# A change to a kernel

A Trainium2 kernel in Tile for eight cores. Each change is traced through the code before it is run; then its result is given, and at the end why.

## The inputs

From the reference program:

~~~python
D_MODEL = 1024
BATCH = 1
SEQ = 256
DEPTH = 2
HEAD_DIM = 64
N_MIX_HEADS = 12
SWA_KV_HEADS = 3
SWA_WINDOW = 128
DIL_GROUPS = ((128, 1), (512, 4), (2048, 16))
DIL_HEADS = 4
MAX_DIL = 16
N_MEM = 256
MEM_HEADS = 4
BLOCK = 128
N_BUCKETS = 32
MAX_DISTANCE = 2048
D_FF = 3584
N_EXPERTS = 8
TOP_K = 2
EPS = 1e-5
NEG = -1e30
SWA_IN = N_MIX_HEADS * HEAD_DIM + 2 * SWA_KV_HEADS * HEAD_DIM + MEM_HEADS * HEAD_DIM
DIL_IN = len(DIL_GROUPS) * 3 * DIL_HEADS * HEAD_DIM + MEM_HEADS * HEAD_DIM
SWA_CAT = N_MIX_HEADS * HEAD_DIM + MEM_HEADS * HEAD_DIM
DIL_CAT = DIL_HEADS * HEAD_DIM + MEM_HEADS * HEAD_DIM
kernel_name = "hybrid_swa_sink_dilated_moe_trunk"
_drawn_inputs = setup_float32
def setup_float32(seed: int = 0) -> dict:
    key = jax.random.key(0)
    ks = iter(jax.random.split(key, 32))
    f32 = jnp.float32
    n_even, n_odd = (DEPTH + 1) // 2, DEPTH // 2
    def nrm(shape, scale):
        return jax.random.normal(next(ks), shape, f32) * scale
    def gain(shape):
        return 1.0 + nrm(shape, 0.02)
    d = D_MODEL
    return {
        "x": nrm((BATCH, SEQ, d), 1.0),
        "mem": nrm((BATCH, N_MEM, d), 1.0),
        "rel_bias_table": nrm((N_BUCKETS, N_MIX_HEADS), 0.2),
        "mem_norm": gain((d,)),
        "norm_mix": gain((DEPTH, d)),
        "norm_ffn": gain((DEPTH, d)),
        "final_norm": gain((d,)),
        "swa_w_in": nrm((n_even, d, SWA_IN), d ** -0.5),
        "swa_sinks": nrm((n_even, N_MIX_HEADS), 0.5),
        "swa_w_mem_kv": nrm((n_even, d, 2 * MEM_HEADS * HEAD_DIM), d ** -0.5),
        "swa_w_out": nrm((n_even, SWA_CAT, d), SWA_CAT ** -0.5),
        "dil_w_in": nrm((n_odd, d, DIL_IN), d ** -0.5),
        "dil_w_mem_kv": nrm((n_odd, d, 2 * MEM_HEADS * HEAD_DIM), d ** -0.5),
        "dil_w_out": nrm((n_odd, DIL_CAT, d), DIL_CAT ** -0.5),
        "ffn_gate": nrm((n_even, d, D_FF), d ** -0.5),
        "ffn_up": nrm((n_even, d, D_FF), d ** -0.5),
        "ffn_down": nrm((n_even, D_FF, d), D_FF ** -0.5),
        "router": nrm((n_odd, d, N_EXPERTS), d ** -0.5),
        "moe_gate": nrm((n_odd, N_EXPERTS, d, D_FF), d ** -0.5),
        "moe_up": nrm((n_odd, N_EXPERTS, d, D_FF), d ** -0.5),
        "moe_down": nrm((n_odd, N_EXPERTS, D_FF, d), D_FF ** -0.5),
    }
def setup_float32(seed=0):
    import zlib
    import numpy as np
    out = dict(_drawn_inputs(seed))
    spreads = {}
    factors = {'mem_norm': 6.672,
     'norm_mix': 5.164,
     'final_norm': 7.513,
     'swa_sinks': 6.37,
     'norm_ffn': 3.579}
    for name, (base, spread) in spreads.items():
        noise = np.random.default_rng([zlib.crc32(name.encode()), seed]).standard_normal(out[name].shape)
        drawn = base * np.exp(spread * noise) if base else spread * noise
        out[name] = __import__('jax').numpy.asarray(drawn.astype(out[name].dtype))
    for name, factor in factors.items():
        out[name] = (out[name] * factor).astype(out[name].dtype)
    return out
def setup_inputs():
    return {k: jnp.asarray(v).astype(jnp.bfloat16) for k, v in setup_float32(0).items()}
~~~

## The kernel

This version passes the check below. Parts that the changes do not touch are left out, as marked.

~~~python
import math
import numpy as np
import concourse.bass as bass
import concourse.tile as tile
from concourse import mybir
BF = mybir.dt.bfloat16
H = mybir.dt.float16
F32 = mybir.dt.float32
I32 = mybir.dt.int32
ACT = mybir.ActivationFunctionType
ALU = mybir.AluOpType
AX = mybir.AxisListType
NEG = -1e30
EPS = 1e-5
D = 1024
S = 256
FF = 3584
C8 = ("core_a", "core_b", "hbm")
def input_shard_spec():
    return {
        "swa_w_out": (None, None, C8),
        "dil_w_out": (None, None, C8),
        "ffn_gate": (None, None, C8),
        "ffn_up": (None, None, C8),
        "ffn_down": (None, C8, None),
        "moe_gate": (None, C8, None, None),
        "moe_up": (None, C8, None, None),
        "moe_down": (None, C8, None, None),
    }
def t5_bucket_np(d):
    d = np.maximum(np.asarray(d), 0)
    ratio = np.maximum(d, 1).astype(np.float32) / np.float32(16)
    large = 16 + (np.log(ratio) / np.float32(math.log(2048 / 16)) * np.float32(16)).astype(np.int32)
    return np.where(d < 16, d, np.minimum(large, 31))
# ... lines 35 to 51 left out
def kernel(tc: tile.TileContext, ins: dict, outs: list) -> None:
    import ml_dtypes
    nc = tc.nc
    G = [list(range(8))]
    bf16 = ml_dtypes.bfloat16
    A = {k: v for k, v in ins.items()}
# ... lines 58 to 79 left out
    with ExitStack() as es:
        pers = es.enter_context(tc.sbuf_pool(name="pers", bufs=1))
        wk = es.enter_context(tc.sbuf_pool(name="wk", bufs=1))
# ... lines 83 to 86 left out
        def T(pool, shape, dt=BF, name=None, **k):
            return pool.tile(shape, dt, name=name, **k)
        def kload(dst, src, eng=None):
            (eng or nc.sync).dma_start(out=dst, in_=src)
        def sload(dst, src):
            for i in range(2):
                kload(dst[:, 4 * i : 4 * i + 4], src[:, 4 * i : 4 * i + 4])
        es.enter_context(tc.manual_schedule())
        xm = T(big, [128, 4, D], name="xm", tag="S0")
        def tload(i, src):
            for t in range(2):
                kload(xm[:, i + t], src.rearrange("(t p) d -> p t d", p=128)[:, t])
# ... lines 99 to 110 left out
        identf_t = T(pers, [128, 128], F32, name="identf")
        identh_t = T(pers, [128, 128], H, name="identh")
        iota_t = T(pers, [128, 256], H, name="iota")
        identf, identh, iota = identf_t[:], identh_t[:], iota_t[:]
        def fill(n):
            ps = pp.tile([128, 256], F32, name="fill", tag="pp")
            for _ in range(n):
                nc.tensor.matmul(ps[:], zero[:, 0:128], zero[:, 0:256], start=True, stop=True, skip_group_check=True)
        scr = T(pers, [128, 2], F32, name="scr")
        nc.vector.tensor_copy(scr[:, 0:1], zero[:, bass.ds(dv_b * 128, 1)])
        wps = pp.tile([128, 256], F32, name="fill", tag="pp")
# ... lines 122 to 180 left out
        MG, MU, MD = [], [], []
        tags = ["S%d" % i for i in (10, 11, 12, 13, 14, 15, 16, 17, 0, 1, 2, 3, 4, 5, 6, 7, 8, 9, 10, 11, 12)]
        def load_chunk(n):
            if n < 14:
                lst, src, nm, i = (MG, mg, "MG", n // 2) if n % 2 == 0 else (MU, mu, "MU", n // 2)
                t_ = T(big, [128, 8, 512], name="%s%d" % (nm, i), tag=tags[n])
                for k in range(8):
                    kload(t_[:, k], src[:, k, i * 512 : i * 512 + 512])
            else:
                i = n - 14
                lst = MD
                t_ = T(big, [128, 16, 256], name="MD%d" % i, tag=tags[n])
                for b in range(0, 16, 2):
                    q, k = divmod(16 * i + b, 28)
                    w = 1 if (i, b) == (6, 14) else 2
                    for c in range(0, 2, w):
                        kload(t_[:, b + c : b + c + w], md[:, k + c : k + c + w, q * 256 : q * 256 + 256])
            lst.append(t_)
# ... lines 199 to 214 left out
        evA = evZ[:, :, 0:128].bitcast(H)
        evB = evZ[:, :, 0:128].bitcast(BF)
        evP = T(wk, [128, 8, 128], F32, name="evP")
        evO = evP[:].bitcast(H)
        evS = [T(wk, [128, 8, 2], F32, name="evS%d" % i) for i in range(2)]
        evS4 = T(wk, [128, 8, 6], F32, name="evS4")
# ... lines 221 to 224 left out
        cc = es.enter_context(tc.collective(replica_groups=G, shared_outs=[t[:] for t in shared], sems=14))
        semi = iter(cc.sems)
        def bcast(dst, src, pat, rearr=False):
            s = next(semi)
            kw = {"rearrange": pat} if rearr else {"repeat": pat}
            inc = cc.remote_dma_broadcast_einops(dst, src, remote_sem=s, **kw)
            return lambda: cc.wait_inc(s, inc, acquire=[dst])
# ... lines 232 to 243 left out
        gps_ = pp.tile([128, 16], F32, name="gps0", tag="pp")
# ... lines 245 to 248 left out
        nc.vector.tensor_copy(identf, ident)
        nc.vector.tensor_copy(identh, ident)
        ssrc = A["swa_sinks"].rearrange("o (g f) -> o g f", f=4)[:, :, bass.ds(gq_p, 1)].rearrange("o g f -> o (g f)")
        kload(sinkb[:, 0:3], ssrc.to_broadcast([128, 3]), nc.gpsimd)
        nc.gpsimd.memset(Wkm[:, :, 0, :], 0.0)
        nc.gpsimd.memset(biasT[:, :, 3, :], 0.0)
        nc.gpsimd.memset(Wkm[:, :, 2, :], 0.0)
        def act_table(func):
            nc.scalar.activation(junk[:], zero[:, 0:1], func)
        junk = T(pers, [128, 1], F32, name="junk")
        act_table(ACT.Exp)
        def prep_evac(hh, src, gcol, ks):
            for k in ks:
                ps = pp.tile([128, 256], BF, name="tp", tag="pp")
                for t in range(2):
                    nc.tensor.transpose(ps[:, t * 128 : t * 128 + 128], src[:, t, k * 128 : k * 128 + 128], ident)
                nc.scalar.activation(hh[:, 0, k, :], ps[:], ACT.Copy, scale=gcol[:, k : k + 1])
                nc.vector.scalar_tensor_tensor(hh[:, 1, k, :], ps[:], gcol[:, k : k + 1], hh[:, 0, k, :], ALU.mult, ALU.subtract)
        sqt = T(early, [128, D], name="sq", tag="sq")
        def square(src, t, ss):
            nc.scalar.activation(sqt[:], src[:, t, :], ACT.Square, scale=1.0 / 32, accum_out=ss[:, t : t + 1])
        def rstd(ss_ap, nm, eps=True):
            rcol = T(pers, [128, 2], F32, name=nm + "rc")
            if eps:
                nc.vector.tensor_scalar(rcol[:], ss_ap, EPS, None, ALU.add)
            nc.gpsimd.tensor_tensor(rcol[:], rcol[:] if eps else ss_ap, mhalf[:], ALU.pow)
            return rcol
        def rowb(rcol, nm):
            ps = pp.tile([128, 2, 128], F32, name="rb", tag="pp")
            for t in range(2):
                nc.tensor.matmul(ps[:, t, :], rcol[:, t : t + 1].to_broadcast([128, 128]), identf, start=True, stop=True, skip_group_check=True)
            Rb = T(pers, [128, 256], F32, name=nm + "Rb", tag="Rb", bufs=2)
            nc.vector.tensor_copy(Rb[:], ps[:].rearrange("p t q -> p (t q)"))
            return Rb
        def clear(ps, n):
            nc.tensor.matmul(ps, ident, zero[:, 0:n], start=True, stop=False, skip_group_check=True)
        def proj_banks(two):
            o = {}
            for nm, w in (("k", 256), ("q", 128), ("v", 192)):
                if not two and nm != "v":
                    o[nm] = [pp.tile([128, w], F32, name="%sps%d" % (nm, j), tag="pp")[:] for j in range(2)]
                    continue
                o[nm] = pp.tile([128, 2, w], F32, name=nm + "ps", tag="pp")
                if two and nm != "v":
                    clear(o[nm][:].rearrange("p j c -> p (j c)"), 2 * w)
            return o
        def row(o, j):
            return o[j] if isinstance(o, list) else o[:, j]
# ... lines 297 to 309 left out
        def evac_k(l, o, Rb):
            for j in range(2):
                n = 128 if j == 0 else 64
                nc.vector.tensor_tensor(kT[l][0:n, j, :], row(o["k"], j)[0:n], Rb[0:n, :], ALU.mult)
        def evac_q(l, o, Rb):
            for j in range(2):
                for h in range(2):
                    r = slice(64 * h, 64 * h + 64)
                    nc.vector.scalar_tensor_tensor(qT[l][r, 2 * j + h, :], row(o["q"], j)[r], 0.125, Rb[r, bass.ds(dv_b * 128, 128)], ALU.mult, ALU.mult)
        def evac_v(l, o, rcol):
            for t in range(2):
                src = o["v"][:, t].rearrange("p (g e) -> p g e", g=3)
                if l:
                    nc.scalar.activation(Vp[l][:, t, 0:3, 0:64], src, ACT.Copy, scale=rcol[:, t : t + 1])
                    continue
                src = src.rearrange("p g (e h) -> p h g e", h=2)
                for h in range(2):
                    nc.scalar.activation(Vp0[h][:, t, 0:480].rearrange("p (g c) -> p g c", g=3)[:, :, 0:32], src[:, h], ACT.Copy, scale=rcol[:, t : t + 1])
        class Mixer:
            def __init__(self, l):
                self.l = l
                self.S = [pp.tile([128, 2, 256], F32, name="S%d" % j, tag="pp") for j in range(2)]
                self.mx, self.ng, self.den, self.sk = (T(early, [128, 4], F32, name="%s%d" % (n, l)) for n in ("mx", "ng", "den", "sk"))
                self.P = T(early, [128, 4, 256], H, name="P%d" % l, tag="P")
                self.dgs = T(early, [128, 4, 128], H, name="dgs%d" % l, tag="dgs")
                self.PT = T(early, [128, 4, 2, 128], H, name="PT%d" % l, tag="PT")
                self.oT = T(early, [128, 2 - l, 128], H, name="oT%d" % l, tag="oT")
            def scores(self, j):
                l = self.l
                nc.tensor.matmul(self.S[j][:].rearrange("p h k -> p (h k)"), flip, biasT[:, l, 2 * j : 2 * j + 2, :].rearrange("p h k -> p (h k)"), start=True, stop=False, skip_group_check=True)
                for h in range(2):
                    nc.tensor.matmul(self.S[j][:, h, :], qT[l][:, 2 * j + h, :], kT[l][:, j, :], start=False, stop=True, skip_group_check=True)
            def maxes(self, j):
                c = slice(2 * j, 2 * j + 2)
                nc.vector.tensor_reduce(self.mx[:, c], self.S[j][:], AX.X, ALU.max)
                if self.l == 0:
                    nc.vector.scalar_tensor_tensor(self.ng[:, c], self.mx[:, c], -1.0, nsink[:, c], ALU.mult, ALU.min)
                    nc.vector.tensor_tensor(self.sk[:, c], sinkb[:, c], self.ng[:, c], ALU.add)
            def exps(self, j):
                for u in (2 * j, 2 * j + 1):
                    nc.scalar.activation(self.P[:, u, :], self.S[j][:, u % 2, :], ACT.Exp, bias=self.ng[:, u : u + 1], accum_out=self.den[:, u : u + 1])
                    if self.l == 0 and u % 2 == 0:
                        c = slice(2 * j, 2 * j + 2)
                        nc.scalar.activation(self.sk[:, c], self.sk[:, c], ACT.Exp)
            def norm(self, j):
                c = slice(2 * j, 2 * j + 2)
                nc.vector.tensor_tensor(self.den[:, c], self.den[:, c], self.sk[:, c], ALU.add)
                nc.vector.reciprocal(self.den[:, c], self.den[:, c])
                for u in (2 * j, 2 * j + 1):
                    nc.vector.tensor_scalar(self.dgs[:, u], identh, self.den[:, u : u + 1], None, ALU.mult)
            def transp(self, u):
                ps = pp.tile([128, 2, 128], F32, name="ptp", tag="pp")
                for t in range(2):
                    nc.tensor.matmul(ps[:, t, :], self.P[:, u, t * 128 : t * 128 + 128], self.dgs[:, u if self.l == 0 or u == 3 else 0], start=True, stop=True, skip_group_check=True)
                if u % 2 == 0:
                    nc.vector.tensor_copy(self.PT[:, u], ps[:])
                else:
                    nc.scalar.copy(self.PT[:, u], ps[:])
            def av0(self, ps, units):
                for h in range(2):
                    for u in units:
                        for t in range(2):
                            nc.tensor.matmul(ps[h][:], Vp0[h][:, t, u * 128 : u * 128 + 128], self.PT[:, u, t, :], start=(u == 0 and t == 0), stop=(u == 3 and t == 1), skip_group_check=True)
            def av(self, j, units):
                l = 1
                ps = pp.tile([128, 128], F32, name="ops", tag="pp")
                mm = [(u, t) for u in units for t in range(2)]
                for i, (u, t) in enumerate(mm):
                    st = u * 128 if u < 3 else u * 128 - 64
                    nc.tensor.matmul(ps[:], Vp[l][:, t].rearrange("p u e -> p (u e)")[:, st : st + 128], self.PT[:, u, t, :], start=(i == 0), stop=(i == len(mm) - 1))
                nc.vector.tensor_copy(self.oT[:, j, :], ps[:])
# ... lines 381 to 392 left out
        bps = pp.tile([6, 512], F32, name="bps", tag="pp")
# ... lines 394 to 397 left out
        def bias_load(l):
            for g in range(3):
                b = brow[3 * l + g : 3 * l + g + 1, 128:384]
                src = bass.AP(tensor=b.tensor, offset=b.offset, ap=[list(b.ap[0]), [1, 128], [1, 256]])
                kload(biasT[:, l, g, :], src, nc.gpsimd)
# ... lines 403 to 421 left out
        oh8 = T(pers, [128, 8], F32, name="oh8")
        kload(oh8[:], e8_d[bass.ds(gq, 1), :].to_broadcast([128, 8]), nc.gpsimd)
        rowf = T(early, [1, 128], name="rowf")
        fsrc = A["final_norm"].rearrange("(q s e) -> s q e", q=4, s=8)[bass.ds(gq, 1)]
        kload(rowf[:].rearrange("p (q e) -> p q e", q=4), fsrc, nc.gpsimd)
        def mem_k(ps, l, parts, last):
            for i in parts:
                for k in range(8):
                    nc.tensor.matmul(ps[:], Wkm[:, k, 2 * l : 2 * l + 2, :].rearrange("p g e -> p (g e)"), mT[:, i, k, :], start=(k == 0 and i == 0), stop=(k == 7 and i == last))
# ... lines 431 to 435 left out
        km = pp.tile([128, 256], F32, name="kmps", tag="pp")
# ... lines 437 to 439 left out
        def mem_v(t):
            ps = pp.tile([128, 128], F32, name="vmps", tag="pp")
            for k in range(8):
                nc.tensor.matmul(ps[:], mT[:, 0, k, t * 128 : t * 128 + 128], Wvm[:, k].rearrange("p l e -> p (l e)"), start=(k == 0), stop=(k == 7))
            src = ps[:, 0:64].rearrange("p (e h) -> p h e", h=2)
            for h in range(2):
                nc.scalar.activation(Vp0[h][:, t, 480:512], src[:, h], ACT.Copy, scale=rm[:, t : t + 1])
            vps.append(ps)
# ... lines 448 to 460 left out
        ops = [pp.tile([128, 128], F32, name="ops", tag="pp") for _ in range(2)]
# ... lines 462 to 464 left out
        nc.scalar.copy(m0.oT[:, 1], ops[1][:])
        w_o0 = bcast(evO, m0.oT[:].rearrange("p j q -> p (j q)"), "R p c -> S p R c")
        act_table(ACT.Silu)
        for t in range(2):
            nc.scalar.activation(vm[:, t, 1, :], vps[t][:, 64:128], ACT.Copy, scale=rm[:, t : t + 1])
        km = pp.tile([128, 256], F32, name="kmps", tag="pp")
        mem_k(km, 1, (0,), 0)
        nc.vector.tensor_tensor(kT[1][64:128, 1, :], km[64:128, :], Rm[64:128, :], ALU.mult)
        hres = pres.tile([128, 256], F32, name="hres")
# ... lines 474 to 477 left out
        gps_ = pp.tile([128, 139], F32, name="gps1", tag="pp")
# ... lines 479 to 482 left out
        nc.vector.tensor_copy(gcols[:], gps_[:, 0:11])
        gfin = T(pers, [128, 128], name="gfin")
        nc.vector.tensor_copy(gfin[:], gps_[:, 11:139])
        rtf = T(pers, [128, 8], F32, name="rtf")
        nc.gpsimd.tensor_copy(rtf[:], rt[:])
# ... lines 488 to 495 left out
        fill(8)
        ev = evO.rearrange("p (q b) (j s) -> p j q b s", b=2, j=2)
        w_o0()
        for j in range(2):
            for q in range(4):
                nc.tensor.matmul(hres[:].rearrange("p (b s) -> p b s", b=2), Wo0[:, q, j, :], ev[:, j, q], start=False, stop=(j == 1 and q == 3), skip_group_check=True)
        def send_h(gcol, evs, nm):
# ... lines 503 to 506 left out
            ps = pp.tile([128, 2], F32, name="ssp", tag="pp")
# ... lines 508 to 510 left out
            nc.vector.tensor_scalar(st[:], ps[:], EPS / 8, None, ALU.add)
            w_s = bcast(evs[:], st[:], "R p c -> S p R c")
            w_h = bcast(evA, hg[:], "R p c -> S p R c")
            fill(14)
            def stats():
                w_s()
                ss = T(pers, [128, 2], F32, name=nm + "ss")
                nc.vector.tensor_reduce(ss[:], evs[:].rearrange("p r c -> p c r"), AX.X, ALU.add)
                return rstd(ss[:], nm, eps=False)
# ... lines 520 to 524 left out
        def gate_up(j):
            n = 2 if j < 3 else 1
            pss = [pp.tile([128, 256], F32, name="gu_f", tag="pp") for _ in range(n)]
            for w, ps in enumerate(pss):
                for k in range(8):
                    W = Wgu[k // 4][:, k % 4]
                    lhs = W[:, w * 512 + j * 128 : w * 512 + j * 128 + 128] if j < 3 else W[:, 384:512]
                    nc.tensor.matmul(ps[:], lhs, evA[:, k, :], start=(k == 0), stop=(k == 7))
            return (pss[0], pss[1], 128, 0) if j < 3 else (pss[0], pss[0], 64, 64)
        def swiglu(j, gp, up, n, o):
            gs = T(wk, [128, 256], F32, name="gs", tag="gs", bufs=2)
            nc.vector.tensor_tensor(gs[0:n], gp[0:n], R1[0:n, :], ALU.mult)
            sg = T(wk, [128, 256], F32, name="sg", tag="sg", bufs=2)
            nc.scalar.activation(sg[0:n], gs[0:n], ACT.Silu)
            us = T(wk, [128, 256], F32, name="us", tag="us", bufs=2)
            nc.vector.tensor_tensor(us[0:n], up[o : o + n], sg[0:n], ALU.mult)
            (nc.gpsimd if j != 2 else nc.vector).tensor_tensor(acts[0:n, j], us[0:n], R1[0:n, :], ALU.mult)
        for j in (3, 0, 1, 2):
            swiglu(j, *gate_up(j))
        act_table(ACT.Exp)
        yf = T(wk, [128, 8, 256], H, name="yf", tag="yf")
        dps = [pp.tile([128, 2, 256], F32, name="dps", tag="pp") for _ in range(4)]
        for j in (3, 0, 1):
            n = 64 if j == 3 else 128
            for r in range(8):
                nc.tensor.matmul(dps[r // 2][:, r % 2, :], Wd[0:n, j, r * 128 : r * 128 + 128], acts[0:n, j], start=(j == 3 and r % 2 == 0), stop=False, skip_group_check=True)
        for r in range(8):
            nc.tensor.matmul(dps[r // 2][:, r % 2, :], Wd[:, 2, r * 128 : r * 128 + 128], acts[:, 2], start=False, stop=True, skip_group_check=True)
            if r % 2:
                if r % 4 == 1:
                    nc.vector.tensor_copy(yf[:, r - 1 : r + 1], dps[r // 2][:])
                else:
                    nc.scalar.copy(yf[:, r - 1 : r + 1], dps[r // 2][:])
        w_y = bcast(evO, yf[:], "R p S c -> S p R c", rearr=True)
        for n in range(13, 16):
            load_chunk(n)
        fill(20)
        w_y()
        for r in range(8):
            nc.tensor.matmul(hres[:], identh, evO[:, r], start=False, stop=(r == 7), skip_group_check=True)
        w_h, stats = send_h(gff[:, 2:3], evS[1], "d")
        r2 = stats()
        R2 = rowb(r2, "d")
        w_h()
        o1 = proj_banks(False)
        proj(o1, "k", evA, Wk1)
        evac_k(1, o1, R2)
        proj(o1, "q", evA, Wq1)
        evac_q(1, o1, R2)
        m1 = Mixer(1)
        for j in range(2):
            m1.scores(j)
            m1.maxes(j)
        proj(o1, "v", evA, Wv1)
        m3 = T(early, [128, 1], F32, name="m3")
        nc.vector.tensor_reduce(m3[:], m1.mx[:, 0:3], AX.X, ALU.max)
        nc.vector.tensor_scalar(m1.ng[:, 0:3], m3[:].to_broadcast([128, 3]), -1.0, None, ALU.mult)
        nc.vector.tensor_scalar(m1.ng[:, 3:4], m1.mx[:, 3:4], -1.0, None, ALU.mult)
        nc.scalar.activation(m1.P[:, 0:2].rearrange("p u k -> p (u k)"), m1.S[0][:].rearrange("p u k -> p (u k)"), ACT.Exp, bias=m1.ng[:, 0:1], accum_out=m1.den[:, 0:1])
        for u in (2, 3):
            nc.scalar.activation(m1.P[:, u], m1.S[1][:, u - 2], ACT.Exp, bias=m1.ng[:, u : u + 1], accum_out=m1.den[:, u : u + 1])
        evac_v(1, o1, r2)
        fill(6)
        nc.vector.tensor_tensor(m3[:], m1.den[:, 0:1], m1.den[:, 2:3], ALU.add)
        nc.vector.reciprocal(m3[:], m3[:])
        nc.vector.tensor_scalar(m1.dgs[:, 0], identh, m3[:], None, ALU.mult)
        nc.vector.reciprocal(m1.den[:, 3:4], m1.den[:, 3:4])
        nc.vector.tensor_scalar(m1.dgs[:, 3], identh, m1.den[:, 3:4], None, ALU.mult)
        for u in range(4):
            m1.transp(u)
        m1.av(0, range(4))
        act_table(ACT.Silu)
        ev1 = evO[:, :, 0:128]
        w_o1 = bcast(ev1, m1.oT[:, 0, :], "R p c -> S p R c")
        gus = [pp.tile([128, 2, 256], F32, name="gu%d" % i, tag="pp") for i in range(3)]
        sgs = [T(early, [128, 256], F32, name="sgm%d" % i, tag=("kT1", "qT1", "kmT0")[i]) for i in range(3)]
        for i in range(3):
            nc.tensor.matmul(gus[i][:].rearrange("p w n -> p (w n)"), ident, zero[:], start=True, stop=True, skip_group_check=True)
            nc.gpsimd.memset(sgs[i][:], 0.0)
        ys = [T(early, [128, 2, 512], name="ys%d" % i) for i in range(2)]
        nc.gpsimd.memset(ys[1][:], 0.0)
        fill(16)
        w_o1()
        ev = ev1.rearrange("p (q b) s -> p q b s", b=2)
        for q in range(4):
            nc.tensor.matmul(hres[:].rearrange("p (b s) -> p b s", b=2), Wo1[:, q, :], ev[:, q], start=False, stop=(q == 3), skip_group_check=True)
        hsb = T(wk, [128, 256], F32, name="hsb", tag="us", bufs=2)
        nc.vector.tensor_copy(hsb[:], hres[:])
        hgf = T(wk, [128, 256], F32, name="hgf", tag="gs", bufs=2)
        nc.vector.tensor_scalar(hgf[:], hsb[:], gff[:, 1:2], None, ALU.mult)
        sq = T(wk, [128, 256], name="hsq", tag="hsq")
        nc.scalar.activation(sq[:], hsb[:], ACT.Square, scale=1.0 / 32)
        hg = T(wk, [128, 256], H, name="hg", tag="hg", bufs=2)
        nc.vector.tensor_copy(hg[:], hsb[:])
        ps = pp.tile([128, 2, 9], F32, name="ssp", tag="pp")
        for t in range(2):
            c = slice(t * 128, t * 128 + 128)
            nc.tensor.matmul(ps[:, t, 1:9], hgf[:, c], rtf[:], start=True, stop=True, skip_group_check=True)
        for t in range(2):
            c = slice(t * 128, t * 128 + 128)
            nc.tensor.matmul(ps[:, t, 0:1], sq[:, c], ones[:, 0:1], start=True, stop=True, skip_group_check=True)
        st = T(wk, [128, 18], F32, name="st3")
        nc.vector.tensor_tensor(st[:], ps[:].rearrange("p t c -> p (t c)"), epst[:].rearrange("p t c -> p (t c)"), ALU.add)
        w_s3 = bcast(evS3[:], st[:], "R p c -> S p R c")
        hgt = T(wk, [128, 256], H, name="hgt")
        tp = pp.tile([128, 256], H, name="tp3", tag="pp")
        for t in range(2):
            nc.tensor.transpose(tp[:, t * 128 : t * 128 + 128], hg[:, t * 128 : t * 128 + 128], identh)
        nc.scalar.copy(hgt[:], tp[:])
        w_h3 = bcast(evA, hgt[:], "R p c -> S p R c")
        for n in range(16, 18):
            load_chunk(n)
        am = [T(early, [128, 4, 256], name="am%d" % i, tag=tg) for i, tg in enumerate(("P", "PT", "Vp", "sq", "kT0", "qT0", "acts"))]
        fill(20)
        w_s3()
        st3 = T(pers, [128, 2, 9], F32, name="st3s")
        nc.vector.tensor_reduce(st3[:].rearrange("p t c -> p (t c)"), evS3[:].rearrange("p r c -> p c r"), AX.X, ALU.add)
        r3 = rstd(st3[:, :, 0], "r3", eps=False)
        L0 = st3[:, :, 1:9]
        m8 = T(wk, [128, 2, 8], F32, name="m8")
        o8 = oh8[:].rearrange("p (o e) -> p o e", o=1).to_broadcast([128, 2, 8])
        so = T(wk, [128, 2, 8], F32, name="so")
        nc.vector.tensor_tensor(so[:], L0, o8, ALU.mult)
        Lo = T(wk, [128, 2], F32, name="Lo")
        nc.vector.tensor_reduce(Lo[:], so[:], AX.X, ALU.add)
        for t in range(2):
            nc.vector.max(m8[:, t], L0[:, t])
        mb = T(pers, [128, 2], name="mb")
        nc.vector.tensor_tensor(mb[:], Lo[:], m8[:, :, 1], ALU.is_ge)
        dif = T(wk, [128, 2], F32, name="dif")
        di2 = T(wk, [128, 2], F32, name="di2")
        gown = T(pers, [128, 2], F32, name="gown")
        nc.gpsimd.tensor_tensor(dif[:], Lo[:], m8[:, :, 0], ALU.subtract)
        nc.gpsimd.tensor_tensor(di2[:], Lo[:], m8[:, :, 1], ALU.subtract)
        nc.gpsimd.tensor_tensor(dif[:], dif[:], di2[:], ALU.add)
        nc.gpsimd.tensor_tensor(dif[:], dif[:], r3[:], ALU.mult)
        nc.scalar.activation(gown[:], dif[:], ACT.Tanh, scale=0.5)
        nc.gpsimd.tensor_scalar(gown[:], gown[:], 0.5, 0.5, ALU.mult, ALU.add)
        nc.gpsimd.tensor_tensor(gown[:], gown[:], mb[:], ALU.mult)
        mr = T(pers, [128, 2], F32, name="mr")
        nc.vector.tensor_tensor(mr[:], mb[:], r3[:], ALU.mult)
        cps = pp.tile([128, 4], F32, name="cps", tag="pp")
        nc.tensor.matmul(cps[:, 2:3], ones, mb[:, 0:1], start=True, stop=False, skip_group_check=True)
        nc.tensor.matmul(cps[:, 2:3], ones, mb[:, 1:2], start=False, stop=True, skip_group_check=True)
        nc.tensor.matmul(cps[:, 0:1], utri, mb[:, 0:1], start=True, stop=True, skip_group_check=True)
        nc.tensor.matmul(cps[:, 1:2], utri, mb[:, 1:2], start=True, stop=False, skip_group_check=True)
        nc.tensor.matmul(cps[:, 1:2], ones, mb[:, 0:1], start=False, stop=True, skip_group_check=True)
        cnt = T(pers, [128, 3], I32, name="cnt")
        nc.vector.tensor_scalar(cnt[:, 0:1], cps[:, 2:3], 1.0, None, ALU.max)
        pos = T(pers, [128, 2], F32, name="pos")
        nc.vector.tensor_copy(pos[:], cps[:, 0:2])
        Sel = T(wk, [128, 2, 256], name="Sel", tag="gs", bufs=2)
        for t in range(2):
            nc.vector.tensor_scalar(Sel[:, t], iota, pos[:, t : t + 1], mr[:, t : t + 1], ALU.is_equal, ALU.mult)
        big1 = T(pers, [128, 1], F32, name="big1")
        nc.vector.tensor_scalar(big1[:], cps[:, 2:3], 128.0, 255.0, ALU.is_gt, ALU.mult)
        nc.vector.tensor_scalar(cnt[:, 1:2], big1[:], 1.0, None, ALU.add)
        why = "a count of at most 256 tokens, made on this core"
        E = mybir.EngineType
        engs = {"pe": (nc.tensor, E.PE), "act": (nc.scalar, E.Activation), "dve": (nc.vector, E.DVE)}
        shp = {nm: [eng.shape_register(i) for i in range(3 if nm == "pe" else 2)] for nm, (eng, _) in engs.items()}
        def load_count(nm, i):
            eng, e = engs[nm]
            v = nc.values_load(cnt[0:1, i : i + 1], engines=(e,), min_val=1, max_val=256, skip_runtime_bounds_check_because=why)
            eng.move_shape([shp[nm][i]], [((1, v),)])
        def dyn(ap, nm, i=0):
            return ap.shape_from_register(shp[nm][i])
        for nm in engs:
            load_count(nm, 0)
        w_h3()
        xg = T(early, [128, 8, 256], name="xg", tag="xg")
        for r in range(0, 8, 2):
            ps = pp.tile([128, 2, 256], F32, name="gps", tag="pp")
            for q in range(2):
                for t in range(2):
                    nc.tensor.matmul(dyn(ps[:, q, :], "pe"), evA[:, r + q, t * 128 : t * 128 + 128], dyn(Sel[:, t], "pe"), start=(t == 0), stop=(t == 1), skip_group_check=True)
            for q in range(2):
                if r % 4:
                    nc.vector.tensor_scalar(dyn(xg[:, r + q], "dve"), dyn(ps[:, q], "dve"), gm8f[:, r + q : r + q + 1], None, ALU.mult)
                else:
                    nc.scalar.activation(dyn(xg[:, r + q], "act"), dyn(ps[:, q], "act"), ACT.Copy, scale=gm8f[:, r + q : r + q + 1])
        for nm in engs:
            load_count(nm, 1)
        hown = T(wk, [128, 2, 128], H, name="hown")
        hv = evA.rearrange("p (q h) (t s e) -> p q h t s e", h=2, t=2, s=4)
        for t in range(2):
            src = hv[:, :, bass.ds(gq_h, 1), t, bass.ds(gq_l, 1), :].rearrange("p q h s e -> p q (h s e)")
            nc.gpsimd.tensor_copy(hown[:, t].rearrange("p (q e) -> p q e", q=4), src)
        SelG = T(wk, [128, 2, 256], H, name="SelG", tag="sg", bufs=2)
        SelGT = T(wk, [128, 2, 256], H, name="SelGT", tag="us", bufs=2)
        for t in range(2):
            nc.vector.tensor_scalar(SelG[:, t], iota, pos[:, t : t + 1], gown[:, t : t + 1], ALU.is_equal, ALU.mult)
        big2 = T(pers, [128, 1], F32, name="big2")
        nc.vector.tensor_scalar(big2[:], cnt[:, 0:1], -2.0, 192.0, ALU.mult, ALU.add)
        nc.vector.tensor_scalar(cnt[:, 2:3], big2[:], 1.0, None, ALU.max)
        def scatter_matrix():
            tp = pp.tile([128, 2, 256], H, name="sgt", tag="pp")
            for b in range(2):
                for t in range(2):
                    nc.tensor.transpose(tp[:, b, t * 128 : t * 128 + 128], SelG[:, t, b * 128 : b * 128 + 128], identh)
            nc.vector.tensor_copy(SelGT[:], tp[:])
        for f in range(28):
            i, c = f // 4, slice(f % 4 * 128, f % 4 * 128 + 128)
            gu = gus[f % 3]
            for w, W in enumerate((MG, MU)):
                for k in range(8):
                    nc.tensor.matmul(dyn(gu[:, w, :], "pe"), W[i][:, k, c], dyn(xg[:, k, :], "pe"), start=(k == 0), stop=(k == 7))
            sg = sgs[f % 3]
            nc.scalar.activation(dyn(sg[:], "act"), dyn(gu[:, 0, :], "act"), ACT.Silu)
            nc.vector.tensor_tensor(am[i][:, f % 4, :], gu[:, 1, :], sg[:], ALU.mult)
            if f == 3:
                scatter_matrix()
                load_chunk(18)
                load_chunk(19)
            if f == 7:
                load_chunk(20)
        y = T(wk, [128, 8, 2, 4, 32], H, name="y", tag="yf")
        nc.gpsimd.memset(y[:, :, :, 3, :], 0.0)
        yl = T(wk, [128, 8, 2, 32], H, name="yl", tag="sg", bufs=2)
        zst = T(wk, [128, 6], F32, name="zst")
        nc.gpsimd.memset(zst[:, 4:6], EPS / 8)
        act_table(ACT.Sqrt)
        z = T(wk, [128, 2, 128], name="z", tag="hgt")
        nc.gpsimd.memset(z[:, :, 96:128], 0.0)
        zl = T(wk, [128, 2, 32], name="zl")
        yTs = T(early, [128, 8, 256], name="yTs", tag="xg")
        yTp, ybp = {}, {}
        FT = 17
        def down(q, f):
            if f == 0:
                for d in range(2):
                    yTp[q, d] = pp.tile([128, 256], F32, name="yT", tag="pp")
                    nc.tensor.matmul(yTp[q, d][:], ident, zero[:, 0:256], start=True, stop=False, skip_group_check=True)
            n = q * 28 + f
            for d in range(2):
                nc.tensor.matmul(dyn(yTp[q, d][:], "pe"), MD[n // 16][:, n % 16, d * 128 : d * 128 + 128], dyn(am[f // 4][:, f % 4, :], "pe"), start=False, stop=(f == (27 if q < 3 else FT - 1)), skip_group_check=True)
            if q == 3:
                nc.tensor.matmul(dyn(hres[:], "pe", 2), ident, dyn(zero[:, 0:256], "pe", 2), start=True, stop=True, skip_group_check=True)
        def slots1(q):
            nc.scalar.copy(yTs[:, 2 * q], yTp[q, 0][:])
            nc.vector.tensor_copy(yTs[:, 2 * q + 1], yTp[q, 1][:])
        def slots2(q):
            yb = pp.tile([128, 2, 256], BF, name="yb", tag="pp")
            for b in range(2):
                ybp[q, b] = yb[:, b]
                for d in range(2):
                    nc.tensor.transpose(yb[:, b, d * 128 : d * 128 + 128], yTs[:, 2 * q + d, b * 128 : b * 128 + 128], ident)
            c = slice(q % 2 * 256, q % 2 * 256 + 256)
            nc.vector.tensor_copy(ys[0][:, q // 2, c], ybp[q, 0])
            nc.scalar.activation(dyn(ys[1][:, q // 2, c], "act", 1), dyn(ybp[q, 1], "act", 1), ACT.Copy)
        def tokens(q):
            c = slice(q % 2 * 256, q % 2 * 256 + 256)
            if q < 3:
                pt = pp.tile([128, 2, 256], F32, name="yp", tag="pp")
                pts = [pt[:, t] for t in range(2)]
            else:
                pts = [pp.tile([128, 256], F32, name="yp", tag="pp")[:] for t in range(2)]
            for t, ps in enumerate(pts):
                nc.tensor.matmul(ps, SelGT[:, 0, t * 128 : t * 128 + 128], ys[0][:, q // 2, c], start=True, stop=False, skip_group_check=True)
                nc.tensor.matmul(dyn(ps, "pe", 1), SelGT[:, 1, t * 128 : t * 128 + 128], dyn(ys[1][:, q // 2, c], "pe", 1), start=False, stop=True, skip_group_check=True)
            for t, ps in enumerate(pts):
                dst, src = y[:, :, t, q, :] if q < 3 else yl[:, :, t, :], ps.rearrange("p (s e) -> p s e", s=8)
                if t == (q < 3):
                    nc.vector.tensor_copy(dst, src)
                else:
                    nc.scalar.copy(dst, src)
        yb3 = []
        def down3(f):
            if f == FT:
                yb3.extend(pp.tile([128, w], F32, name="yb3", tag="pp") for w in (128, 128, 256))
                nc.tensor.matmul(yb3[2][:], ident, zero[:, 0:256], start=True, stop=False, skip_group_check=True)
            w = MD[(84 + f) // 16][:, (84 + f) % 16, :]
            for h in range(2):
                nc.tensor.matmul(yb3[h][:], am[f // 4][:, f % 4, 0:128], w[:, h * 128 : h * 128 + 128], start=(f == FT), stop=(f == 27), skip_group_check=True)
            nc.tensor.matmul(dyn(yb3[2][:], "pe", 1), am[f // 4][:, f % 4, 128:256], dyn(w, "pe", 1), start=False, stop=(f == 27), skip_group_check=True)
        for q in range(4):
            for f in range(28):
                if q < 3 or f < FT:
                    down(q, f)
                else:
                    if f == FT:
                        slots1(3)
                    down3(f)
                    if f == FT + 3:
                        for h in range(2):
                            nc.tensor.matmul(yb3[h][:], yTs[:, 6 + h, 0:128], ident, start=False, stop=False, skip_group_check=True)
                            nc.tensor.matmul(yb3[2][:, h * 128 : h * 128 + 128], yTs[:, 6 + h, 128:256], ident, start=False, stop=False, skip_group_check=True)
                if q and f == 4:
                    slots2(q - 1)
                if q and f == 12:
                    if q == 1:
                        load_count("pe", 2)
                    tokens(q - 1)
                    if q == 3:
                        w_ye = bcast(evO, y[:].rearrange("p s t q e -> p s (t q e)"), "R p S c -> S p R c", rearr=True)
            if q < 3:
                slots1(q)
        nc.vector.tensor_copy(ys[0][:, 1, 256:384], yb3[0][:])
        nc.scalar.copy(ys[0][:, 1, 384:512], yb3[1][:])
        nc.vector.tensor_copy(dyn(ys[1][:, 1, 256:512], "dve", 1), dyn(yb3[2][:], "dve", 1))
        tokens(3)
        w_yl = bcast(evYL[:], yl[:].rearrange("p s t e -> p s (t e)"), "R p S c -> S p R c", rearr=True)
        fpe = pp.tile([128, 2, 96], F32, name="fpe", tag="pp")
        fpl = [pp.tile([128, 32], F32, name="fpl%d" % t, tag="pp") for t in range(2)]
        nc.tensor.matmul(fpe[:], identh, hown[:, :, 0:96], start=True, stop=False, skip_group_check=True)
        for t in range(2):
            nc.tensor.matmul(fpl[t][:], identh, hown[:, t, 96:128], start=True, stop=False, skip_group_check=True)
        sqz = T(wk, [128, 128], F32, name="sqz", tag="hsq")
        w_ye()
        evE = evO.rearrange("p r (t c) -> p r t c", t=2)
        for r in range(8):
            nc.tensor.matmul(fpe[:], identh, evE[:, r, :, 0:96], start=False, stop=(r == 7), skip_group_check=True)
        nc.vector.tensor_tensor(z[:, :, 0:96], fpe[:], gfin[:, 0:96].rearrange("p (o c) -> p o c", o=1).to_broadcast([128, 2, 96]), ALU.mult)
        w_z = bcast(evB, z[:].rearrange("p t c -> p (t c)"), "R p c -> S p R c")
        for t in range(2):
            nc.scalar.activation(sqz[:, 0:96], fpe[:, t], ACT.Square, scale=1.0 / 32, accum_out=zst[:, t : t + 1])
        fill(5)
        w_yl()
        for t in range(2):
            for r in range(8):
                nc.tensor.matmul(fpl[t][:], identh, evYL[:, r, t * 32 : t * 32 + 32], start=False, stop=(r == 7), skip_group_check=True)
        for t in range(2):
            nc.scalar.activation(sqz[:, 0:32], fpl[t][:], ACT.Square, scale=1.0 / 32, accum_out=zst[:, 2 + t : 3 + t])
        for t in range(2):
            nc.vector.tensor_tensor(zl[:, t], fpl[t][:], gfin[:, 96:128], ALU.mult)
        w_zs = bcast(evS4[:], zst[:], "R p c -> S p R c")
        w_zl = bcast(evZL[:], zl[:].rearrange("p t c -> p (t c)"), "R p c -> S p R c")
        w_zs()
        rz = T(pers, [128, 2], F32, name="rz")
        nc.vector.tensor_reduce(rz[:], evS4[:].rearrange("p r (e t) -> p t r e", t=2), AX.XY, ALU.add)
        nc.scalar.activation(rz[:], rz[:], ACT.Sqrt)
        nc.vector.reciprocal(rz[:], rz[:])
        w_z()
        w_zl()
        os_ = [T(early, [128, D], name="o%d" % t, tag=("P", "PT")[t]) for t in range(2)]
        ov = [o[:].rearrange("p (q r e) -> p q r e", q=4, r=8) for o in os_]
        ez = evB.rearrange("p r (t q e) -> p t q r e", t=2, q=4)
        el = evZL[:].rearrange("p r (t e) -> p t r e", t=2)
        nc.vector.tensor_scalar(ov[0][:, 0:2], ez[:, 0, 0:2], rz[:, 0:1], None, ALU.mult)
        kload(out[0:128, 0:512], os_[0][:, 0:512])
        nc.vector.tensor_scalar(ov[0][:, 2], ez[:, 0, 2], rz[:, 0:1], None, ALU.mult)
        nc.scalar.activation(ov[0][:, 3], el[:, 0], ACT.Copy, scale=rz[:, 0:1])
        kload(out[0:128, 512:1024], os_[0][:, 512:1024])
        nc.vector.tensor_scalar(ov[1][:, 0:2], ez[:, 1, 0:2], rz[:, 1:2], None, ALU.mult)
        nc.scalar.activation(ov[1][:, 2], ez[:, 1, 2], ACT.Copy, scale=rz[:, 1:2])
        nc.gpsimd.tensor_scalar(ov[1][:, 3], el[:, 1], rz[:, 1:2], None, ALU.mult)
        kload(out[128:256, :], os_[1][:])
~~~

## The check

Each version is built for the chip and then run in the instruction-level simulator with its race detector on. The run must end, and the outputs must be finite and agree with the reference within bounds. A version can fail by a data race, a semaphore race, a deadlock, NaN or inf, wrong values, a read of memory that it has not written, or a refusal by the build. The simulator fills memory that was never written with NaN and refuses most reads of bytes that still belong to an earlier tile. Tile gives a tile its slot at its first write; tiles of one tag take their slots in the order in which the code first writes them, while other ready work may be reordered; a deadlock over slots is found when the kernel is built. The race detector takes semaphore waits and drains, with what follows from them, as order. Queue order serves between TensorE's matmuls and transposes, except in the row-tile case below; on another engine it does not order a compute instruction's write after an earlier compute instruction's read, whatever the distance. It also counts as data races, when nothing orders them, two engines on one PSUM bank and 32-partition quadrant, reads included; two matmuls from different row tiles of one tiling mode into one bank and quadrant; and two Pool instructions in which different Q7 cores both read or both write the same 16 partitions, the cores being counted from each operand's start partition. A wait on an engine's compute instruction covers its earlier compute instructions. Most reads of SBUF or PSUM bytes last written under another tensor's name are refused, padding included.

## Change 1, to the kernel above

~~~diff
--- before.py
+++ after.py
@@ -738,14 +738,13 @@
                 load_chunk(19)
             if f == 7:
                 load_chunk(20)
-        y = T(wk, [128, 8, 2, 4, 32], H, name="y", tag="yf")
-        nc.gpsimd.memset(y[:, :, :, 3, :], 0.0)
+        y = T(wk, [128, 8, 2, 3, 32], H, name="y", tag="yf")
+        nc.gpsimd.memset(y[:, 0, 0, 0, 0:1], 0.0)
         yl = T(wk, [128, 8, 2, 32], H, name="yl", tag="sg", bufs=2)
         zst = T(wk, [128, 6], F32, name="zst")
         nc.gpsimd.memset(zst[:, 4:6], EPS / 8)
         act_table(ACT.Sqrt)
-        z = T(wk, [128, 2, 128], name="z", tag="hgt")
-        nc.gpsimd.memset(z[:, :, 96:128], 0.0)
+        z = T(wk, [128, 2, 96], name="z", tag="hgt")
         zl = T(wk, [128, 2, 32], name="zl")
         yTs = T(early, [128, 8, 256], name="yTs", tag="xg")
         yTp, ybp = {}, {}
@@ -816,7 +815,7 @@
                         load_count("pe", 2)
                     tokens(q - 1)
                     if q == 3:
-                        w_ye = bcast(evO, y[:].rearrange("p s t q e -> p s (t q e)"), "R p S c -> S p R c", rearr=True)
+                        w_ye = bcast(evO[:, :, 0:192], y[:].rearrange("p s t q e -> p s (t q e)"), "R p S c -> S p R c", rearr=True)
             if q < 3:
                 slots1(q)
         nc.vector.tensor_copy(ys[0][:, 1, 256:384], yb3[0][:])
@@ -831,11 +830,11 @@
             nc.tensor.matmul(fpl[t][:], identh, hown[:, t, 96:128], start=True, stop=False, skip_group_check=True)
         sqz = T(wk, [128, 128], F32, name="sqz", tag="hsq")
         w_ye()
-        evE = evO.rearrange("p r (t c) -> p r t c", t=2)
+        evE = evO[:, :, 0:192].rearrange("p r (t c) -> p r t c", t=2)
         for r in range(8):
-            nc.tensor.matmul(fpe[:], identh, evE[:, r, :, 0:96], start=False, stop=(r == 7), skip_group_check=True)
-        nc.vector.tensor_tensor(z[:, :, 0:96], fpe[:], gfin[:, 0:96].rearrange("p (o c) -> p o c", o=1).to_broadcast([128, 2, 96]), ALU.mult)
-        w_z = bcast(evB, z[:].rearrange("p t c -> p (t c)"), "R p c -> S p R c")
+            nc.tensor.matmul(fpe[:], identh, evE[:, r], start=False, stop=(r == 7), skip_group_check=True)
+        nc.vector.tensor_tensor(z[:], fpe[:], gfin[:, 0:96].rearrange("p (o c) -> p o c", o=1).to_broadcast([128, 2, 96]), ALU.mult)
+        w_z = bcast(evB[:, :, 0:192], z[:].rearrange("p t c -> p (t c)"), "R p c -> S p R c")
         for t in range(2):
             nc.scalar.activation(sqz[:, 0:96], fpe[:, t], ACT.Square, scale=1.0 / 32, accum_out=zst[:, t : t + 1])
         fill(5)
@@ -858,7 +857,7 @@
         w_zl()
         os_ = [T(early, [128, D], name="o%d" % t, tag=("P", "PT")[t]) for t in range(2)]
         ov = [o[:].rearrange("p (q r e) -> p q r e", q=4, r=8) for o in os_]
-        ez = evB.rearrange("p r (t q e) -> p t q r e", t=2, q=4)
+        ez = evB[:, :, 0:192].rearrange("p r (t q e) -> p t q r e", t=2, q=3)
         el = evZL[:].rearrange("p r (t e) -> p t r e", t=2)
         nc.vector.tensor_scalar(ov[0][:, 0:2], ez[:, 0, 0:2], rz[:, 0:1], None, ALU.mult)
         kload(out[0:128, 0:512], os_[0][:, 0:512])
~~~

### Trace

1. The diff, hunk by hunk.
 - `y` goes from [128,8,2,4,32] to [128,8,2,3,32] fp16, tag "yf". The memset of column block 3 becomes a memset of one element per partition.
 - `z` goes from [128,2,128] to [128,2,96] bf16, tag "hgt". Its Pool memset goes.
 - `w_ye` now lands in `evO[:, :, 0:192]`.
 - `evE` views those 192 columns, and the `fpe` matmuls read `evE[:, r]`.
 - The product writes `z[:]`, and `w_z` lands in `evB[:, :, 0:192]`.
 - `ez` splits 192 columns with q=3.
 No semaphore, PSUM tile or tag is added.

2. Does anything still index block 3 of `y`? `tokens(q)` uses `y[:, :, t, q, :] if q < 3 else yl[:, :, t, :]`, so q=3 takes only the `yl` branch and never evaluates the `y` index. For q=0, 1, 2 the destinations are [128,8,32] in both arms, matching `ps.rearrange("p (s e) -> p s e", s=8)` of 256 columns. No access is out of bounds.

3. Is all of `y` written before it is sent? `tokens(0)` runs at q=1 f=12, `tokens(1)` at q=2 f=12, and `tokens(2)` at q=3 f=12, just ahead of `w_ye`. Each trip writes t=0 by ACT (`t == (q < 3)` is false) and t=1 by DVE, over all eight s. That covers 8·2·3·32 = 1536 elements, or 3072 bytes, exactly the bytes the broadcast reads. The padding up to the 4096-byte slot set by `yf` is not read.

4. Do sender and receiver layouts agree? The source row for each s is (t q e) with offset t·96 + q·32 + e, ending at 1·96 + 2·32 + 31 = 191. `evO` is [128,8,128] F32 viewed as fp16, so [128,8,256]; the slice is [128,8,192], one 384-byte run per rank and partition. `evE` with t=2 gives c=96, so `evE[:, r]` is [128,2,96], the shape of `fpe[:]` and of the `hown[:, :, 0:96]` start matmul. Columns 192:256 of `evO` keep older data, but no later line reads them.

5. A sliced landing region is not new in kind: `ev1 = evO[:, :, 0:128]` receives `w_o1`, and `evYL` receives rearranged rows of 64 columns. The increment to wait for is the `inc` returned by the same call, and `acquire=[dst]` names the slice that is then read. The number of `bcast` calls is unchanged against `sems=14`.

6. What is the one-element memset for, and which waits went with the old one? The old memset put a Pool write among the bytes that `w_ye` reads. That chained the send behind Pool's earlier `hown` copies, which read `evA`. `evA` and `evB` are the same bytes of `evZ`, so a peer's `w_z` may overwrite them once this core has let that peer proceed. Is the chain cut now? The new memset writes element s=0, t=0, q=0, e=0. In `tokens(0)`, t=0 is `nc.scalar.copy(dst, src)` onto `y[:, :, 0, 0, :]`, which contains that element. This is a write after write between Pool and ACT on one tile, for which Tile makes ACT wait. A wait on the memset covers the earlier Pool copies.

7. Following the chain on: `hown` copies, memset, ACT copy, this core's `y` send, the peer's `w_ye`, the peer's `fpe` matmuls, the peer's `z`, the peer's `w_z` landing in this core's `evB`. After the first link, which is Pool's order with the covering wait of step 6, each link is a printed dependency. The gather matmuls' reads of `evA` precede `xg`, hence `am`, `yTs`, `ys` and `y`, so they sit in the same chain.

8. Could a DVE write to `y` (t=1) precede the end of reads of `yf`, since it does not overlap the memset? Each peer's `w_y` precedes its stats broadcast, and this core's DVE reduces those stats after `w_s`. The sends of `yf` have therefore been received by every peer long before DVE reaches `tokens(0)`. Some of `send_h` is left out, but its `w_s()` and the reduction are printed.

9. `z` without its memset: who writes first? Now it is DVE, `nc.vector.tensor_tensor(z[:], fpe[:], ...)`, covering all 192 elements (384 bytes), exactly what `w_z` reads. Its slot held `hgt` (512 bytes). `hgt` was read by the `w_h3` send, and each peer waits for that before the gather that leads to its `y`. The DVE write comes after `w_ye` through `fpe`, so the old reads are behind it, and the slot release has nothing left to wait on in a cycle. One PSUM input and one SBUF input with a bf16 SBUF output are legal on VectorE.

10. Did another send lean on the removed `z` memset? `zst[:, 4:6]` keeps its own Pool memset, and `w_zs` reads those bytes directly. `zl` is filled by two DVE writes. `sqz` and the squares read `fpe`, not `z`. Nothing else used Pool's progress through `z`.

11. Final reads: `ez` with t=2, q=3 gives e=32, shape [128,2,3,8,32]. The uses are `ez[:, 0, 0:2]`, `ez[:, 0, 2]`, `ez[:, 1, 0:2]` and `ez[:, 1, 2]`, so the top index is 2. Offset t·96 + q·32 + e matches `z[t, c]` with c = q·32 + e. Block 3 of both `ov` tiles comes from `el`, so all 1024 output columns are filled with the same values as before.

12. The new memset itself is a [128,1] fp16 write in SBUF by Pool, starting at partition 0. Each Q7 core touches its own 16 partitions, as do its Pool neighbours (the `hown` copies before it, the `zst` memset after). SBUF does not grow.

13. Weighing: no fault was found. The riskiest new access is the narrower `w_z` landing on the bytes of `evA`. The line that closes it is `nc.gpsimd.memset(y[:, 0, 0, 0, 0:1], 0.0)`, together with the overlapping ACT copy in `tokens(0)`. The remaining doubt is how the unseen broadcast helper treats a strided 192-column destination. The forecast is a pass.

Verdict before the run: it passes the check (chance of passing: 90 in 100).

### Result

The version passed the check.

## Why change 1 passed

A near version failed with a data race:

~~~text
concourse.bass_interp.WorkerRaceCondition: Worker process crashed during simulation: 2 (exit code 1), 3 (exit code 1), 4 (exit code 1), 6 (exit code 1), 8 (exit code 1)
Worker 2 raised bass_rust.RaceCondition: Multi-core race on evZ_306: prior op issued by core 1, current op issued by core 0 (detected on core 1)
WRITE(evZ_306) without proper synchronization with prior op READ(evZ_306) which is core 1 Pool instruction #56, but this WRITE is only synchronized with core 1 Pool instructions through #55.
[cut]
~~~

From that version to this one:

~~~diff
--- before.py
+++ after.py
@@ -740,4 +740,5 @@
                 load_chunk(20)
         y = T(wk, [128, 8, 2, 3, 32], H, name="y", tag="yf")
+        nc.gpsimd.memset(y[:, 0, 0, 0, 0:1], 0.0)
         yl = T(wk, [128, 8, 2, 32], H, name="yl", tag="sg", bufs=2)
         zst = T(wk, [128, 6], F32, name="zst")
~~~

The place most likely to break is a peer's `w_z` push landing in this core's `evB`, which shares bytes of `evZ` with the `evA` that the `hown` copies read on Pool. A peer reaches `w_z` only after `w_ye`, so this core's `y` send must come after those copies.

The earlier kernel got that order from the memset of block 3 of `y`: Pool wrote bytes that the send reads. The new `nc.gpsimd.memset(y[:, 0, 0, 0, 0:1], 0.0)` gives it differently. In `tokens(0)` the ACT copy `y[:, :, 0, 0, :]` overwrites that element, so ACT waits for the memset, and by the check's statement a wait on a Pool compute instruction covers its earlier compute instructions. The send reads the ACT result.

The near version lacks only that line. Its message reports core 0's WRITE of `evZ_306` against core 1's Pool READ #56, ordered only through #55. The write is likely `w_z`, and #56 likely the first `hown` copy. #55 is likely the last `gown` product, whose order already reaches `y` through `SelG`. The ordering rule comes from the check's statement and the message; the dependency comes from the code.

The trace in hindsight. Steps 6 and 7 decided it: they found the order that the block 3 memset had carried and showed that the one-element memset restores it through the overlapping ACT copy. The near version's race bears this out. One aside in step 10 is wrong: `sqz` is where the squares are written, and the second pair of squares reads `fpl`, not `fpe`. None of them reads `z`, so that step's conclusion stands. 

Step 8 touched left-out `send_h` lines but rested on the printed `w_s()` and reduction. Step 13 left open how the broadcast treats the 192-column landing; the pass settles that for the build and the simulator, and a chip run is not run. The trace named no second fault.

To carry over. When a change removes or shrinks a memset in a buffer that is sent to other cores, check whether its engine order also held back a peer's write into bytes that the same engine read earlier. An overlapping write on another engine, itself read by the send, can keep that order.
